# A change to a kernel

A Trainium2 kernel in Tile. Each change is traced through the code before it is run; then its result is given, and at the end why.

## The inputs

From the reference program:

~~~python
D_MODEL = 2048
BATCH = 1
SEQ = 512
DEPTH = 1
D_A = D_MODEL // 2
HEAD_SIZE = 64
N_HEADS_A = D_A // HEAD_SIZE
LORA_W = 64
LORA_A = 64
D_B = D_MODEL // 2
CONV_GROUPS = 16
CONV_WIDTH = 3
N_BRANCH = 2
RMS_EPS = 1e-6
GN_EPS = 64e-5
COLS_A = 3 * D_A + LORA_W + LORA_A
OFF_ZA = COLS_A
OFF_B = OFF_ZA + D_A
OFF_GATE = OFF_B + 4 * D_B
N_IN = OFF_GATE + N_BRANCH * D_MODEL
kernel_name = "hybrid_rwkv7_shortconv_gated_merge"
_drawn_inputs = setup_inputs
def setup_inputs(seed: int = 0) -> dict:
    key = jax.random.key(seed)
    ks = jax.random.split(key, 24)
    L, D = DEPTH, D_MODEL
    nrm = lambda k, s, sc: jax.random.normal(k, s, jnp.float32) * sc
    return {
        "x": nrm(ks[0], (BATCH, SEQ, D), 1.0),
        "c": nrm(ks[1], (BATCH, D), 1.0),
        "ada_w": nrm(ks[2], (L, D, 3 * D), 0.5 * D ** -0.5),
        "ada_b": nrm(ks[3], (L, 3 * D), 0.01),
        "pre_gain": 1.0 + nrm(ks[4], (L, D), 0.05),
        "post_gain": 1.0 + nrm(ks[5], (L, D), 0.05),
        "w_in": nrm(ks[6], (L, D, N_IN), D ** -0.5),
        "mu_shift": jax.random.uniform(ks[7], (L, COLS_A), jnp.float32),
        "w0": nrm(ks[8], (L, D_A), 1.0),
        "w2": nrm(ks[9], (L, LORA_W, D_A), 0.5 * LORA_W ** -0.5),
        "a0": nrm(ks[10], (L, D_A), 0.5),
        "a2": nrm(ks[11], (L, LORA_A, D_A), 0.5 * LORA_A ** -0.5),
        "k_k": 0.85 + nrm(ks[12], (L, D_A), 0.05),
        "k_a": 1.0 + nrm(ks[13], (L, D_A), 0.05),
        "r_k": nrm(ks[14], (L, N_HEADS_A, HEAD_SIZE), 0.1),
        "lnx_gain": 1.0 + nrm(ks[15], (L, D_A), 0.05),
        "lnx_bias": nrm(ks[16], (L, D_A), 0.01),
        "conv_w": nrm(ks[17], (L, CONV_WIDTH, D_B), CONV_WIDTH ** -0.5),
        "p_a": nrm(ks[18], (L, D_A, D), D_A ** -0.5),
        "p_b": nrm(ks[19], (L, D_B, D), D_B ** -0.5),
        "w_out": nrm(ks[20], (L, D, D), D ** -0.5),
    }
def setup_inputs(seed=0):
    import zlib
    import numpy as np
    out = dict(_drawn_inputs(seed))
    spreads = {}
    factors = {'ada_b': 4.421,
     'post_gain': 3.69,
     'w2': 3.985,
     'k_k': 36.959,
     'k_a': 4.656,
     'lnx_gain': 6.495,
     'lnx_bias': 51.062}
    for name, (base, spread) in spreads.items():
        noise = np.random.default_rng([zlib.crc32(name.encode()), seed]).standard_normal(out[name].shape)
        drawn = base * np.exp(spread * noise) if base else spread * noise
        out[name] = __import__('jax').numpy.asarray(drawn.astype(out[name].dtype))
    for name, factor in factors.items():
        out[name] = (out[name] * factor).astype(out[name].dtype)
    return out
~~~

## The kernel

This version passes the check below. Parts that the changes do not touch are left out, as marked.

~~~python
import math
from contextlib import ExitStack
import concourse.bass as bass
import concourse.tile as tile
from concourse import mybir
from concourse._compat import with_exitstack
F32 = mybir.dt.float32
F32R = mybir.dt.float32r
I32 = mybir.dt.int32
AF = mybir.ActivationFunctionType
ALU = mybir.AluOpType
PSUM = bass.MemoryType.PSUM
DRAM = bass.MemoryType.DRAM
P = 128
T = 512
D = 2048
KT = D // P
DA = 1024
NP = DA // P
NH = 2
HS = 64
C = 64
NC = T // C
HB = C // 2
RMS_EPS = 1e-6
GN_EPS = 64e-5
NQ = D // T
DECAY = math.exp(-0.5)
MAGIC = 0x5F3759DF
WAIT = dict(w=9.41, a=1.49, k=5.88, kk=8.64, g0=9.5, g=2.2, inv=80.0, p=2.0, y=2.0, t=1.3, z=1.3, u=2.0,
            s=4.4, n=25.0, b=12.0)
STEP = 0.66
URGENT = 3000
T_R, T_K, T_V, T_LORA, T_ZA, T_BG, T_CG, T_HB, T_ZB, T_GA, T_GB = 0, 8, 16, 24, 25, 33, 41, 49, 57, 65, 81
NT_IN = 97
PRM = {}
# ... lines 37 to 41 left out
NPRM = _n
NY = 3
NYC = 10
NM = 42
NGB, NGA = 16, 12
BANKS = dict(mm=2, pg=2, pc=2, py=1, sm=1)
NR = 4
NTMP = 7
RAW = 4
GROUPS = ((0, 1), (1, 1), (2, 2), (4, 4), (8, 4), (12, 4))
NX = 3
NXY = 0
FIRST = (T_R, T_K, T_V, T_LORA) + tuple(t + i for i in range(NX) for t in (T_CG, T_HB, T_BG, T_ZB))
ND = 8
NPE = 1
LOOK = 3
NADA = 12
AHEAD = 2
KPOOL = 4
KREST = 8
PMOD = 2
PSH = 1
ACOL = 20.0
ASTEP = 7.5
AACC = 5.5
JLATE = 8
ALATE = 10.0
AMOD = 4.0
@with_exitstack
def trunk(ctx: ExitStack, tc: tile.TileContext, xT_d, x_d, prm_d, ada1_d, ada2_d, rows_d, w_d, lora_d, pa_d, pb_d,
          wo_d, out_d):
    nc = tc.nc
    V, A, G, TE, S = nc.vector, nc.scalar, nc.gpsimd, nc.tensor, nc.sync
    cst = ctx.enter_context(tc.tile_pool(name="cst", bufs=1))
    hp = ctx.enter_context(tc.tile_pool(name="hp", bufs=1))
    wp = ctx.enter_context(tc.tile_pool(name="wp", bufs=1))
    ev = ctx.enter_context(tc.tile_pool(name="ev", bufs=1))
    yp = ctx.enter_context(tc.tile_pool(name="yp", bufs=NY))
    dp = ctx.enter_context(tc.tile_pool(name="dp", bufs=2, space=DRAM))
    psp = ctx.enter_context(tc.tile_pool(name="psp", bufs=1, space=PSUM))
    def bank(tag, name, n=T):
        return psp.tile([P, T], F32, tag=tag, bufs=BANKS[tag], name=name)[:, 0:n]
    def yslot(name, dt=F32, pool=yp):
        return pool.tile([P, T], dt, tag="ys", name=name)
    prm = cst.tile([P, NPRM], F32, name="prm")
    A.dma_start(prm, prm_d)
    def pc(name, i, n=1):
        o = PRM[name] + i
        return prm[:, o:o + n]
    ident = cst.tile([P, P], F32, name="ident")
    G.memset(ident, 1.0)
    G.affine_select(ident, ident, [[-1, P]], ALU.is_equal, 0.0, base=0, channel_multiplier=1)
    ones = cst.tile([P, C], F32, name="ones")
    G.memset(ones, 1.0)
    hsum = ev.tile([P, T], F32, tag="cv", bufs=1, name="hsum")[:, 0:P]
# ... lines 97 to 99 left out
    hsumr = cst.tile([P, P], F32R, name="hsumr")
    V.tensor_copy(hsumr, hsum)
    gmask = cst.tile([P, P], F32, name="gmask")
    G.memset(gmask, 1.0)
    for r0 in (0, C):
# ... lines 105 to 107 left out
    twoid = cst.tile([P, C], F32, name="twoid")
    V.tensor_copy(twoid[0:C, :], ident[0:C, 0:C])
    V.tensor_copy(twoid[C:P, :], ident[C:P, C:P])
    omu = cst.tile([P, 25], F32, name="omu")
    V.tensor_scalar(omu, pc("mu", 0, 25), -1.0, 1.0, ALU.mult, ALU.add)
    hw0 = cst.tile([P, 16], F32, name="hw0")
    V.tensor_scalar(hw0, pc("w0", 0, 16), 0.5, None, ALU.mult)
    oka = cst.tile([P, 8], F32, name="oka")
    V.tensor_scalar(oka, pc("ka", 0, 8), -1.0, 1.0, ALU.mult, ALU.add)
    def hslot(name, dt=F32R):
        return hp.tile([P, T], dt, tag="h", bufs=2 * KT, name=name)
    hH, hL = [None] * KT, [None] * KT
    def rsqrt(y, s, u, it=3):
        V.tensor_scalar(y.bitcast(I32), s.bitcast(I32), 1, None, ALU.logical_shift_right)
        V.tensor_scalar(y.bitcast(I32), y.bitcast(I32), -1, MAGIC, ALU.mult, ALU.add)
        for _ in range(it):
            V.tensor_tensor(u, y, y, ALU.mult)
            V.scalar_tensor_tensor(u, u, -0.5, s, ALU.mult, ALU.mult)
            V.scalar_tensor_tensor(y, u, 1.5, y, ALU.add, ALU.mult)
    def split(H, L, src, eng=G):
        A.activation(H, src, AF.Copy)
        eng.tensor_tensor(L, src, H.bitcast(F32), ALU.subtract)
    def quarter(src, name):
        raw = wp.tile([P, 4, P], F32, tag="raw", bufs=RAW, name=f"raw_{name}")
        S.dma_start(raw, src)
        H = wp.tile([P, 4, P], F32R, tag="wH", bufs=4, name=f"wH_{name}")
        L = wp.tile([P, 4, P], F32R, tag="wL", bufs=4, name=f"wL_{name}")
        split(H, L, raw)
        return H, L
    def three(ps, wH, wL, xH, xL, start, stop):
        TE.matmul(ps, wH, xH, start=start, stop=False)
        TE.matmul(ps, wH, xL, start=False, stop=False)
        TE.matmul(ps, wL, xH, start=False, stop=stop)
    def product(ps, src, rH, rL, name):
        n = len(rH)
        for q in range(n // 4):
            H, L = quarter(src(q), f"{name}_{q}")
            for i in range(4):
                k = 4 * q + i
                three(ps, H[:, i, :], L[:, i, :], rH[k], rL[k], k == 0, k == n - 1)
# ... lines 148 to 169 left out
    def evac_z(ps, name):
        th = ev.tile([P, T], F32, tag="th", bufs=1, name=f"th_{name}")
        A.activation(th, ps, AF.Tanh, scale=0.5)
        o = yslot(name)
        V.scalar_tensor_tensor(o, th, 1.0, ps, ALU.add, ALU.mult)
        return o
    cs = cst.tile([P, KT], F32, name="cs")
# ... lines 177 to 181 left out
    gp = mixers.enter_context(tc.tile_pool(name="gp", bufs=1 + NX))
    for i in range(1 + NX):
        g4 = gp.tile([P, 4, T], F32, tag="Gm", name=f"firsts{i}")
        first.update({t: g4[:, k, :] for k, t in enumerate(FIRST[4 * i:4 * i + 4])})
    yb_s = dp.tile([NP, P, T], F32, tag="yb", bufs=1, name="yb_s")
    hold = {}
    def use_cg(i, ps):
        cg = ev.tile([P, T], F32, tag="cv", bufs=1, name=f"cg{i}")
        A.activation(cg, ps, AF.Copy)
        hold["cg", i] = cg
    def use_hb(i, ps):
        u = ev.tile([P, T], F32, tag="u", bufs=1, name=f"u{i}")
        V.tensor_tensor(u, ps, hold.pop(("cg", i)), ALU.mult)
        v = ev.tile([P, T], F32, tag="cv", bufs=1, name=f"cv{i}")
        A.activation(v, u, AF.Copy, scale=pc("cw", 16 + i))
        V.scalar_tensor_tensor(v[:, 1:T], u[:, 0:T - 1], pc("cw", 8 + i), v[:, 1:T], ALU.mult, ALU.add)
        V.scalar_tensor_tensor(v[:, 2:T], u[:, 0:T - 2], pc("cw", i), v[:, 2:T], ALU.mult, ALU.add)
        hold["cv", i] = v
    def use_bg(i, ps):
        V.tensor_tensor(hold["cv", i], ps, hold["cv", i], ALU.mult)
    def use_zb(i, ps):
        yb = evac_z(ps, f"yb{i}")
        V.scalar_tensor_tensor(yb, hold.pop(("cv", i)), 0.5, yb, ALU.mult, ALU.mult)
        S.dma_start(yb_s[i], yb)
    USES = ((T_CG, use_cg), (T_HB, use_hb), (T_BG, use_bg), (T_ZB, use_zb))
    with tc.tile_pool(name="ap", bufs=1) as ap:
# ... lines 208 to 210 left out
        cpad = ap.tile([P, KT, 32], F32, name="cpad")
        G.memset(cpad, 0.0)
        V.tensor_copy(cpad[:, :, 0:1], cs.unsqueeze(2))
        ab1 = ap.tile([P, KT], F32, name="ab1")
        V.tensor_scalar(ab1, pc("ab", KT, KT), 1.0, None, ALU.add)
        ada, accs, ready, found = {}, {}, set(), []
        def part(j, kk):
            return ada[j][kk // 4][:, kk % 4, :], cs[:, kk:kk + 1]
        def fetch(j):
            ada[j] = [ap.tile([P, 4, 2 * P], F32, tag="ada", bufs=NADA, name=f"ada{j}_{i}") for i in range(4)]
            for i in (2, 3, 0, 1):
                S.dma_start(ada[j][i], ada1_d[j][:, 4 * i:4 * i + 4, :])
        def columns(j):
            nd = ND if j >= NPE else 0
            p4 = bank("sm", f"p4_{j}", 2 * P)
            order = list(range(8, KT)) + list(range(nd, 8))
            for i, kk in enumerate(order):
                if i == 8:
                    yield
                g = 32 * (i % 4)
                TE.matmul(p4[g:g + 32, :], cpad[:, kk, :], part(j, kk)[0], start=(i < 4), stop=(i >= len(order) - 4),
                          tile_position=(0, g))
            acc = [ap.tile([P, 2 * P], F32, tag=f"acc{i}", bufs=3, name=f"acc{j}_{i}") for i in range(2 if nd else 1)]
            accs[j] = acc[0]
            if nd:
                for kk in range(nd):
                    t = acc[(kk + 1) % 2]
                    if kk < 2:
                        V.tensor_scalar(t, *part(j, kk), None, ALU.mult)
                    else:
                        V.scalar_tensor_tensor(t, *part(j, kk), t, ALU.mult, ALU.add)
                V.tensor_tensor(acc[0], acc[0], acc[1], ALU.add)
                V.tensor_tensor(acc[0], acc[0], p4, ALU.add)
            else:
                V.tensor_copy(acc[0], p4)
        def modulate(j):
            pm = bank("py", f"pm{j}", 2)
            for i in range(2):
                TE.matmul(pm[:, i:i + 1], accs[j][:, i * P:(i + 1) * P], ones[:, 0:1], start=True, stop=True)
            md = ap.tile([P, 2], F32, tag="md", bufs=2, name=f"md{j}")
            V.tensor_scalar(md[:, 1:2], pm[:, 1:2], ab1[:, j:j + 1], pc("pre", j), ALU.add, ALU.mult)
            V.tensor_tensor(md[:, 0:1], pm[:, 0:1], pc("ab", j), ALU.add)
            xs = ap.tile([P, T], F32, tag="t", bufs=3, name=f"xs{j}")
            V.scalar_tensor_tensor(xs, xT[j], md[:, 1:2], found[0], ALU.mult, ALU.mult)
            hH[j], hL[j] = hslot(f"hH{j}"), hslot(f"hL{j}")
            A.activation(hH[j], xs, AF.Identity, bias=md[:, 0:1])
            V.scalar_tensor_tensor(hL[j], xs, md[:, 0:1], hH[j].bitcast(F32), ALU.add, ALU.subtract)
        blocks = [(k0, n, FIRST[t0:t0 + 4 // n]) for k0, n in GROUPS for t0 in range(0, len(FIRST), 4 // n)
                  if k0 < KREST or t0 < 4]
        loaded = []
        def load():
            if len(loaded) == len(blocks):
                return
            k0, n, ts = blocks[len(loaded)]
            nm = f"{k0}_{ts[0]}"
            raw = wp.tile([P, 4, P], F32, tag="raw", bufs=RAW, name=f"fraw{nm}")
            ts = sorted(ts)
            step = ts[1] - ts[0] if n < 4 else 1
            (S if len(loaded) < AHEAD else A).dma_start(
                raw.rearrange("p (i k) c -> p i k c", k=n),
                w_d[ts[0]:ts[-1] + 1:step, k0 // 4, :, k0 % 4:k0 % 4 + n, :].rearrange("i p k c -> p i k c"))
            H = wp.tile([P, 4, P], F32R, tag="wH", bufs=4, name=f"fH{nm}")
            L = wp.tile([P, 4, P], F32R, tag="wL", bufs=4, name=f"fL{nm}")
            split(H, L, raw)
            loaded.append((H, L, {t: n * i for i, t in enumerate(ts)}))
        fetch(0)
        for _ in range(AHEAD):
# ... lines 278 to 280 left out
        def rms():
            pss = bank("py", "pss")
            for k in range(KT):
                sq = ap.tile([P, T], F32, tag="t", bufs=3, name=f"sq{k}")
# ... lines 285 to 287 left out
            sums = ap.tile([P, T], F32, tag="t", bufs=3, name="sums")
            A.activation(sums, pss, AF.Copy)
            yield
            pst = bank("pc", "pst", 4)
            for i in range(4):
                TE.matmul(pst[:, i:i + 1], sums[:, i * P:(i + 1) * P], ones[:, 0:1], start=True, stop=True)
            yield
            with tc.high_priority():
                ms = ap.tile([P, 3, 4], F32, name="ms")
                V.tensor_scalar(ms[:, 0], pst, 1.0 / (32 * D), RMS_EPS, ALU.mult, ALU.add)
                rsqrt(ms[:, 1], ms[:, 0], ms[:, 2])
                rsb = ap.tile([P, 4, P], F32, tag="t", bufs=3, name="rsb")
                V.tensor_copy(rsb, ms[:, 1].unsqueeze(2).to_broadcast([P, 4, P]))
                psr = bank("py", "psr").rearrange("p (a b) -> p a b", a=4)
                for i in range(4):
                    TE.matmul(psr[:, i, :], rsb[:, i, :], ident, start=True, stop=True)
                rstd = ap.tile([P, T], F32, name="rstd")
                V.tensor_copy(rstd, psr.rearrange("p a b -> p (a b)"))
                found.append(rstd)
        def firsts():
            for b, (k0, n, ts) in enumerate(blocks):
                H, L, at = loaded[b]
                load()
                for t in ts:
                    ps = bank(("mm", "pg", "pc")[FIRST.index(t) % 3], f"fps{k0}_{t}")
                    for k in range(n):
                        while k0 + k not in ready:
                            yield True
                        three(ps, H[:, at[t] + k, :], L[:, at[t] + k, :], hH[k0 + k], hL[k0 + k], k == 0, k == n - 1)
                        yield
                    if 0 < k0 <= KPOOL and FIRST.index(t) % PMOD < PSH:
                        s = ap.tile([P, T], F32, tag="s", bufs=2, name=f"fs{k0}_{t}")
                        A.activation(s, ps, AF.Copy)
                        G.tensor_tensor(first[t], first[t], s, ALU.add)
                    elif k0:
                        V.tensor_tensor(first[t], ps, first[t], ALU.add)
                    else:
                        A.activation(first[t], ps, AF.Copy)
        start = {}
        for j in range(KT):
            start["c", j] = ACOL + ASTEP * j - (2.0 if j < NPE else 0)
            start["m", j] = start["c", j] + (AACC if j < JLATE else ALATE)
            start["h", j] = start["m", j] + AMOD
        todo = sorted(start, key=lambda e: start[e])
        todo.remove(("c", 0))
        now, stream = start[todo[0]], firsts()
        with tc.manual_schedule(engines={mybir.EngineType.PE}):
            with tc.high_priority(offset=URGENT // 2):
                c0, r0 = columns(0), rms()
                for g in (r0, r0, c0, c0, r0):
                    next(g, None)
            fetch(LOOK)
            while stream or todo:
                while todo and (start[todo[0]] <= now or not stream):
                    what, j = todo.pop(0)
                    if what == "c":
                        with tc.high_priority(offset=URGENT // 2):
                            list(columns(j))
                        if j + LOOK < KT:
                            fetch(j + LOOK)
                        now += 1.25
                    elif what == "m":
                        with tc.high_priority(offset=URGENT):
                            modulate(j)
                        now += 0.3
                    else:
                        ready.add(j)
                if stream:
                    try:
                        if next(stream):
                            now = max(now, start[todo[0]])
                        else:
                            now += STEP
                    except StopIteration:
                        stream = None
    early = [("b", j, T_GB + j) for j in range(NGB)] + [("a", j, T_GA + j) for j in range(NGA)]
    gate_s = {e[:2]: k for k, e in enumerate(early)}
    th_s = dp.tile([len(early), P, T], F32, tag="th", bufs=1, name="th_s")
    ya_s = dp.tile([NP, P, T], F32, tag="ya", bufs=1, name="ya_s")
    with tc.tile_pool(name="rp", bufs=1) as rp:
        def tmp(name, dt=F32):
            return rp.tile([P, T], dt, tag="t", bufs=NTMP, name=name)
        def c3(t):
            return t.rearrange("p (c t) -> p c t", c=NC)
        def within(ps, w, H, L):
            TE.matmul(ps, w, H, start=True, stop=False)
            TE.matmul(ps, w, L, start=False, stop=True)
        def lerp(dst, ps, i):
            m = ev.tile([P, T], F32, tag="th", bufs=1, name=f"lm{i}")
            A.activation(m, ps, AF.Copy, scale=pc("mu", i))
            V.scalar_tensor_tensor(dst[:, 1:T], ps[:, 1:T], omu[:, i:i + 1], m[:, 0:T - 1], ALU.mult, ALU.add)
            V.tensor_scalar(dst[:, 0:1], ps[:, 0:1], omu[:, i:i + 1], None, ALU.mult)
        keep = rp.tile([P, NC // 2, C], F32, name="keep")
        G.memset(keep, 1.0)
        G.memset(keep[:, :, 0:1], 0.0)
        la = tmp("la")
        lerp(la, first[T_LORA], T_LORA)
        A.activation(la[0:HS, :], la[0:HS, :], AF.Tanh)
        twin = tmp("twin")
        S.dma_start(twin[HS:P, :], la[0:HS, :])
        S.dma_start(twin[0:HS, :], la[HS:P, :])
        laH = [rp.tile([P, T], F32R, name=f"laH{i}") for i in range(2)]
        laL = rp.tile([P, T], F32R, name="laL")
        wz = rp.tile([P, 2, P], F32R, name="wz")
        halves = (slice(0, HS), slice(HS, P))
        for i, b in enumerate(halves):
            A.activation(laH[i][b, :], la[b, :], AF.Copy)
            G.tensor_tensor(laL[b, :], la[b, :], laH[i][b, :].bitcast(F32), ALU.subtract)
            A.activation(wz[halves[1 - i], i], ident[halves[1 - i], :], AF.Copy, scale=0.0)
            A.activation(laH[i][halves[1 - i], :], twin[halves[1 - i], :], AF.Copy)
        def lowrank(ps, w, i):
            TE.matmul(ps, w, laH[i], start=True, stop=False)
            TE.matmul(ps, wz[:, i], laL, start=False, stop=True)
        def small(name):
            return bank("sm", f"ps_{name}")
        def prepare(j, got, out):
            n = f"_{j}"
            wa = rp.tile([P, 2, P], F32R, tag="wa", name="wa" + n)
            raw = tmp("raw" + n).rearrange("p (a b c) -> p a b c", a=2, b=2)
            S.dma_start(raw[:, 0], lora_d[j])
            for i, b in enumerate(halves):
                o = halves[1 - i]
                A.activation(wa[b, i], raw[b, 0, i], AF.Copy)
                A.activation(wz[b, i], raw[b, 0, i], AF.Copy)
                A.activation(raw[o, 1, i].bitcast(F32R), raw[o, 0, i], AF.Copy)
                G.tensor_tensor(wa[o, i], raw[o, 0, i], raw[o, 1, i], ALU.subtract)
            yield 0, WAIT["w"]
            psw = small("w" + n)
            lowrank(psw, wa[:, 0], 0)
            lw = tmp("lw" + n)
            A.activation(lw, psw, AF.Tanh, bias=hw0[:, j:j + 1], scale=0.5)
            V.tensor_scalar(lw, lw, -0.5 * DECAY, -0.5 * DECAY, ALU.mult, ALU.add)
            cum3 = c3(lw)
# ... lines 421 to 423 left out
            dec = rp.tile([P, NC, C + 1], F32, tag="dec", name="dec" + n)
            G.memset(dec[:, :, 0:1], 1.0)
            A.activation(dec[:, :, 1:C + 1], cum3, AF.Exp)
            A.activation(lw, lw, AF.Exp, scale=-1.0)
            end = rp.tile([P, NC], F32, tag="end", bufs=2, name="end" + n)
            A.activation(end.unsqueeze(2), dec[:, :, C:C + 1], AF.Copy)
            yield 0.5, WAIT["a"]
            psa = small("a" + n)
            lowrank(psa, wa[:, 1], 1)
            a = tmp("a" + n)
            A.activation(a, psa, AF.Tanh, bias=hw0[:, 8 + j:9 + j], scale=0.5)
            V.tensor_scalar(a, a, 0.5, 0.5, ALU.mult, ALU.add)
            while "k" not in got:
                yield 0, 0
            kr = got["k"]
            sq = tmp("sq" + n)
            A.activation(sq, kr, AF.Square, scale=pc("kk", j))
            sH, sL = tmp("sH" + n, F32R), tmp("sL" + n, F32R)
            split(sH, sL, sq)
            yield 0.5, WAIT["k"]
            psk = small("k" + n)
            within(psk, hsumr, sH, sL)
            V.tensor_scalar(sq, psk, 1e-24, None, ALU.max)
            kk = tmp("kk" + n)
            rsqrt(kk, sq, tmp("ku" + n))
            V.scalar_tensor_tensor(kk, kr, pc("kk", j), kk, ALU.mult, ALU.mult)
            u = tmp("u" + n)
            G.tensor_scalar(u, a, pc("ka", j), oka[:, j:j + 1], ALU.mult, ALU.add)
            V.tensor_tensor(kr, kr, u, ALU.mult)
            yield 0.5, WAIT["kk"]
            while "r" not in got or at["chain"] < j - 1:
                yield 0, 0
            rr, vv = got["r"], got["v"]
            AR = rp.tile([P, NC, P], F32, tag="AR", bufs=2, name="AR" + n)
            BK = blocks_of(j)
            V.tensor_tensor(a, kk, a, ALU.mult)
            for h, b in enumerate(halves):
                o = halves[1 - h]
                V.scalar_tensor_tensor(AR[b, :, b], c3(kk)[b], -1.0, dec[b, :, 0:C], ALU.mult, ALU.mult)
                V.tensor_tensor(BK[b, :, 0, b], c3(a)[b], cum3[b], ALU.mult)
                V.tensor_tensor(AR[b, :, o], c3(rr)[b], dec[b, :, 1:C + 1], ALU.mult)
                V.tensor_tensor(BK[b, :, 1, b], c3(kr)[b], cum3[b], ALU.mult)
            V.scalar_tensor_tensor(kr, rr, pc("rk", j), kr, ALU.mult, ALU.mult)
            bHL = tmp("bH" + n, F32R), tmp("bL" + n, F32R)
            split(*bHL, kr)
            out.update(AR=AR, end=end, vpad=got["vpad"])
            at["ops"] = j + 1
# ... lines 471 to 473 left out
            bon = rp.tile([P, T], F32, tag="bon", bufs=2, name="bon" + n)
# ... lines 475 to 477 left out
        BKs = [rp.tile([P, NC, 2, P], F32, name="BK0"), gp.tile([P, NC, 2, P], F32, tag="Gm", name="BK1")]
        GG = rp.tile([P, 2, NC, P], F32, name="GG0")
        XB = rp.tile([P, NC, P], F32, name="XB")
        SB = rp.tile([P, 2, P], F32, name="SB")
        UB = rp.tile([P, P], F32, name="UB")
# ... lines 483 to 485 left out
        def room_of(name, zero=False):
            if name not in rooms:
                rooms[name] = gp.tile([P, 2, NC, P], F32, tag="Gm", name=name)
                if zero:
                    G.memset(rooms[name], 0.0)
            return rooms[name][:, 0], rooms[name][:, 1]
        def blocks_of(j):
            if j == 1:
                G.memset(BKs[1], 0.0)
            return BKs[j % 2]
        def invert(j, AR, out, **_):
            n = f"_{j}"
            yield 0, WAIT["g0"]
            GB, GK = room_of("GG") if j % 2 else (GG[:, 0], GG[:, 1])
            BK = BKs[j % 2]
            for c0 in (0, 4):
                for i, g in enumerate((GB, GK)):
                    pg = four("pg", f"pg{n}_{c0}_{i}")
                    for k in range(4):
# ... lines 505 to 507 left out
            NB = NH * NC * 2
            s1 = dp.tile([NH * NC, 2, HB, HB], F32, tag="s1", name="s1" + n)
# ... lines 510 to 513 left out
            M = rp.tile([P, NC * P], F32, tag="M", name="M" + n)
            wide = lambda r: M[r:r + NB].rearrange("p (a b) -> p a b", a=HB)
            part = lambda i, h: M[blk[h][1], i * NC * HB:(i + 1) * NC * HB].rearrange("p (c t) -> p c t", c=NC)
            X, XT = wide(0), wide(C)
            S.dma_start(X, s1.rearrange("q b s t -> (q b) s t"))
            G.memset(M[0:NB, 0:NC * P:HB + 1], 1.0)
            for s in range(HB - 1):
                m = HB - 1 - s
                w = rp.tile([P, 16 * 16], F32, tag="invt", name=f"invt{n}_{s}")
# ... lines 523 to 527 left out
            s2 = dp.tile([NH * NC, 2, HB, HB], F32, tag="s2", name="s2" + n)
            S.dma_start(s2.rearrange("q b t j -> (q b) t j"), X)
            V.tensor_copy(XT, X.rearrange("p t j -> p j t"))
            s3 = dp.tile([NH * NC, 2, HB, HB], F32, tag="s3", name="s3" + n)
# ... lines 532 to 537 left out
            def lower(name, left, right):
                ps = [bank("pg", f"{name}{h}{n}", NC * HB).rearrange("p (c t) -> p c t", c=NC) for h in range(NH)]
                for c in range(NC):
                    for h in range(NH):
                        l, r = left(h, c), right(h, c)
                        row = h * C + (HB if name == "py" else 0)
                        TE.matmul(ps[h][blk[h][1], c, :], l, r, start=True, stop=True,
                                  tile_position=(row, h * C + HB))
                return ps
# ... lines 547 to 555 left out
        def four(tag, name):
            return bank(tag, name).rearrange("p (a b) -> p a b", a=4)
        def chunks(j, AR, GB, GK, bon, end, vpad, za, **_):
            n = f"_{j}"
            VB, YB = room_of("VY", True)
            Z, Kt = room_of("ZK")
            BK = BKs[j % 2]
# ... lines 563 to 593 left out
            for c in range(NC):
# ... lines 595 to 601 left out
                for b in halves:
                    A.activation(UB[b, b], o1[b, b], AF.Copy)
                if 0 < c < NC - 1:
                    A.activation(S1, S0, AF.Copy, scale=end[:, c:c + 1])
                yield 0.45, WAIT["u"]
                if c < NC - 1:
                    TE.matmul(o2, Kt[:, c, :], VB[:, c, :], start=True, stop=False)
                TE.matmul(o2, Z[:, c, :], UB, start=(c == NC - 1), stop=True)
                if c < NC - 1:
                    for b in halves:
                        e = end[b, c:c + 1]
                        if c:
                            V.scalar_tensor_tensor(S1[b, b], o2[b, b], e, S1[b, b], ALU.mult, ALU.add)
                        else:
                            V.tensor_scalar(S1[b, b], o2[b, b], e, None, ALU.mult)
                if c % 4 == 3:
                    for h in range(NH):
                        b, o = halves[h], halves[1 - h]
                        A.activation(yt[o, c - 3:c + 1, :], p1[o, :, b], AF.Copy)
                        V.tensor_tensor(yt[o, c - 3:c + 1, :], p2[o, :, b], yt[o, c - 3:c + 1, :], ALU.add)
                yield 0.45, WAIT["s"]
            at["chain"] = j + 1
            st = rp.tile([P, 4, NC], F32, tag="st", name="st" + n)
            m, s, rs, ru = (st[:, i, :] for i in range(4))
            V.tensor_reduce(m, yt, mybir.AxisListType.X, ALU.add)
            V.tensor_scalar(m, m, 1.0 / HS, None, ALU.mult)
            V.tensor_tensor(yt, yt, m.unsqueeze(2).to_broadcast([P, NC, C]), ALU.subtract)
            sq = tmp("ysq" + n).rearrange("p (c v) -> p c v", c=NC)
            A.activation(sq, yt, AF.Square)
# ... lines 631 to 633 left out
            for h in range(NH):
                b, o = halves[h], halves[1 - h]
                V.tensor_tensor(YB[o, :, b], yt[o], rs[o].unsqueeze(2).to_broadcast([C, NC, C]), ALU.mult)
            yield 0.0, WAIT["n"]
            yps = bank("pc", "y" + n)
            for c in range(NC):
                TE.matmul(yps[:, c * C:(c + 1) * C], YB[:, c, :], twoid, start=True, stop=True)
            y = tmp("y" + n)
            A.activation(y, yps, AF.Identity, bias=pc("lb", j), scale=pc("lg", j))
            G.tensor_tensor(y, y, bon, ALU.add)
            yield 1.8, 0.0
# ... lines 645 to 650 left out
        def col(t, name, use, k0=0):
            ps = bank("mm", f"ps_{name}")
            for q in range(k0 // 4, KT // 4):
                H, L = quarter(w_d[t, q], f"{name}_{q}")
                for i in range(4):
                    k = 4 * q + i
                    three(ps, H[:, i, :], L[:, i, :], hH[k], hL[k], k == k0, k == KT - 1)
                    if k < KT - 1:
                        yield
            with tc.high_priority(offset=URGENT // 2):
                use(ps)
            yield
        za, rkv, ops = {}, [dict() for _ in range(NP)], [dict() for _ in range(NP)]
        def use_rkv(j, t, ps):
            if t // NP == 2:
                pad = rp.tile([P, T + 2 * C], F32, tag="v", bufs=2, name=f"v{t}")
                d = pad[:, C:C + T]
            else:
                d = rp.tile([P, T], F32, tag="rk", bufs=2, name=f"rk{t}")
            lerp(d, ps, t)
            if t // NP == 2:
                G.memset(pad[:, 0:C], 0.0)
                G.memset(pad[:, C + T:], 0.0)
                rkv[j]["vpad"] = pad
            rkv[j]["rkv"[t // NP]] = d
        def use_conv(i, t, f, ps):
            if i < NX:
                V.tensor_tensor(first[t], ps, first[t], ALU.add)
                ps = first[t]
            f(i, ps)
            if NXY <= i < NX and f is use_zb:
                at["extra"] += 1
        def use_za(j, ps):
            za[j] = evac_z(ps, f"za{j}")
        def use_gate(k, ps):
            th = yslot(f"th{k}")
            A.activation(th, ps, AF.Tanh, scale=0.5)
            S.dma_start(th_s[k], th)
        for t in (T_K, T_V, T_R):
            use_rkv(0, t, first[t])
        triples = [(j, t) for j in range(1, NP) for t in (T_K, T_V, T_R)]
        convs = [(t + i, f, i) for i in list(range(NXY, NX)) + list(range(NXY)) + list(range(NX, NP)) for t, f in USES]
        gates = list(range(NP))
        waiting = list(early)
        turned, begun = set(), {0}
        at = {"ops": 0, "inv": 0, "chunks": 0, "extra": 0, "turned": 0, "chain": 0}
        def room(j):
            return at["ops"] >= j and (j < NR - 2 or j - (NR - 2) in turned)
        def main():
            while triples or convs or gates or waiting:
                if triples and at["extra"] == NX - NXY and (triples[0][1] != T_K or room(triples[0][0])):
                    j, t = triples.pop(0)
                    begun.add(j)
                    yield from col(t + j, f"c{t + j}", lambda ps: use_rkv(j, t + j, ps))
                elif gates and gates[0] <= at["chunks"] + (0 if convs else 1):
                    j = gates.pop(0)
                    yield from col(T_ZA + j, f"c{T_ZA + j}", lambda ps: use_za(j, ps))
                elif convs:
                    t, f, i = convs.pop(0)
                    yield from col(t, f"c{t}", lambda ps: use_conv(i, t, f, ps), KREST if i < NX else 0)
                elif waiting:
                    b, j, t = waiting.pop(0)
                    yield from col(t, f"c{t}", lambda ps: use_gate(gate_s[b, j], ps))
                else:
                    yield True
        def side(name, behind, make):
            for j in range(NP):
                while not behind(j):
                    yield 0, 0
                yield from make(j)
                at[name] = j + 1
        drive(main(), [
            [side("chunks", lambda j: at["inv"] > j and "bon" in ops[j], lambda j: chunks(j, za=za, **ops[j])),
             0.0, URGENT],
            [side("inv", lambda j: at["ops"] > j,
                  lambda j: invert(j, out=ops[j], **ops[j])), 0.0, 0],
            [side("ops", lambda j: j in begun, lambda j: prepare(j, rkv[j], ops[j])), 0.0, 0]])
    mixers.close()
    with tc.tile_pool(name="mp", bufs=1) as mp, tc.tile_pool(name="yc", bufs=NYC) as yc:
        def mslot(name, dt=F32):
            return mp.tile([P, T], dt, tag="ms", bufs=NM, name=name)
        def gated(j, tg, p_d, yH, yL, name):
            if (name, j) in gate_s:
                th = ev.tile([P, T], F32, tag=("th", "cv")[j % 2], bufs=1, name=f"th_{name}{j}")
                S.dma_start(th, th_s[gate_s[name, j]])
            else:
                ps1 = bank("mm", f"pg_{name}{j}")
                product(ps1, lambda q: w_d[tg + j, q], hH, hL, f"g{name}{j}")
                th = ev.tile([P, T], F32, tag="th", bufs=1, name=f"th_{name}{j}")
                A.activation(th, ps1, AF.Tanh, scale=0.5)
            ps2 = bank("pg", f"py_{name}{j}")
            product(ps2, lambda q: p_d[j, q], yH, yL, f"p{name}{j}")
            return th, ps2
        bHL = [(mslot(f"bH{i}", F32R), mslot(f"bL{i}", F32R)) for i in range(NP)]
        for i in range(NP):
            yb = yslot(f"yb{i}", pool=yc)
            S.dma_start(yb, yb_s[i])
            split(*bHL[i], yb, V)
        bH, bL = zip(*bHL)
        gg = [mslot(f"gg{n}") for n in range(NQ)]
        onesr = mp.tile([P, P], F32R, name="onesr")
        for i in range(2):
            V.tensor_copy(onesr[:, i * C:(i + 1) * C], ones)
        def gate_part(n, kk, slot):
            sl = slice(n * T, (n + 1) * T)
            row = slot(f"gr{n}_{kk}")
            S.dma_start(row, ada2_d[kk, :, sl])
            if kk:
                V.scalar_tensor_tensor(gg[n], row, cs[:, kk:kk + 1], gg[n], ALU.mult, ALU.add)
            else:
                V.tensor_scalar(gg[n], row, cs[:, 0:1], None, ALU.mult)
        def gate_row(n, slot):
            sl = slice(n * T, (n + 1) * T)
            pg = bank("pg", f"pgate{n}")
            gH, gL = slot(f"gH{n}", F32R), slot(f"gL{n}", F32R)
            split(gH, gL, gg[n], V)
            TE.matmul(pg, onesr, gH, start=True, stop=False)
            TE.matmul(pg, onesr, gL, start=False, stop=True)
            for i, op in ((0, ALU.add), (1, ALU.mult)):
                row = slot(f"row{n}_{i}")
                S.dma_start(row, rows_d[i:i + 1, sl].to_broadcast([P, T]))
                V.tensor_tensor(gg[n], gg[n] if i else pg, row, op)
        def gate_parts(n, slot):
            for _ in range(n):
                if parts:
                    e = parts.pop(0)
                    gate_part(e // KT, e % KT, slot)
                    if e % KT == KT - 1:
                        gate_row(e // KT, slot)
        parts = list(range(NQ * KT))
        mr = [None] * KT
        for j in range(KT):
            th, ps2 = gated(j, T_GB, pb_d, bH, bL, "b")
            mr[j] = mslot(f"m{j}")
            V.scalar_tensor_tensor(mr[j], th, 1.0, ps2, ALU.add, ALU.mult)
            gate_parts(3, lambda name, dt=F32: yslot(name, dt, yc))
        aH, aL = [], []
        for i in range(NP):
            if i < NP - 1:
                ya = ev.tile([P, T], F32, tag=("cv", "u")[i % 2], bufs=1, name=f"ya{i}")
                S.dma_start(ya, ya_s[i])
            else:
                ya = za[i]
            H = yslot(f"aH{i}", F32R, yc)
            L = yslot(f"aL{i}", F32R) if i < NY - 1 else mslot(f"aL{i}", F32R)
            split(H, L, ya, V)
            aH.append(H)
            aL.append(L)
        mH, mL = [], []
        for j in range(KT):
            th, ps2 = gated(j, T_GA, pa_d, aH, aL, "a")
            V.scalar_tensor_tensor(th, th, 1.0, ps2, ALU.add, ALU.mult)
            m = ev.tile([P, T], F32, tag="u", bufs=1, name=f"mm{j}")
            G.tensor_tensor(m, th, mr[j], ALU.add)
            H, L = mslot(f"mH{j}", F32R), mslot(f"mL{j}", F32R)
            A.activation(H, m, AF.Copy, scale=0.5)
            V.scalar_tensor_tensor(L, m, 0.5, H.bitcast(F32), ALU.mult, ALU.subtract)
            mH.append(H)
            mL.append(L)
            gate_parts(4, mslot)
        o = [[None] * NQ for _ in range(4)]
        ssq = cst.tile([P, 4, NQ], F32, name="ssq")
        def wo(n, k, last):
            raw = mslot(f"wo{n}_{k}") if last else wp.tile([P, T], F32, tag="raw", bufs=RAW, name=f"wo{n}_{k}")
            S.dma_start(raw, wo_d[k, :, n * T:(n + 1) * T])
            if last:
                H, L = hslot(f"oH{k}"), hslot(f"oL{k}")
            else:
                H = wp.tile([P, T], F32R, tag="wH", bufs=4, name=f"oH{n}_{k}")
                L = wp.tile([P, T], F32R, tag="wL", bufs=4, name=f"oL{n}_{k}")
            split(H, L, raw, V if last else G)
            return H, L
        def osum(i, n, ps):
            sq = ev.tile([P, T], F32, tag="th", bufs=1, name=f"osq{i}_{n}")
            A.activation(sq, ps, AF.Square, accum_out=ssq[:, i, n:n + 1])
        def omm(ps, i, k, W):
            m0 = slice(i * P, (i + 1) * P)
            three(ps, mH[k][:, m0], mL[k][:, m0], W[0], W[1], k == 0, k == KT - 1)
        for n in range(NQ - 1):
            tags = ("pc", "pc", "py", "sm") if n % 2 == 0 else ("mm", "mm", "pg", "pg")
            pso = [bank(tags[i], f"po{n}_{i}") for i in range(4)]
            for k in range(KT):
                W = wo(n, k, False)
                for i in range(4):
                    omm(pso[i], i, k, W)
            for i in range(4):
                o[i][n] = yslot(f"o{i}_{n}", pool=yc if n < 2 else yp)
                osum(i, n, pso[i])
                V.tensor_tensor(o[i][n], pso[i], gg[n], ALU.mult)
        Ws = [wo(NQ - 1, k, True) for k in range(KT)]
        for i in range(4):
            rs = cst.tile([P, 4], F32, tag="rs", bufs=2, name=f"ors{i}")
            V.tensor_reduce(rs[:, 0:1], ssq[:, i, 0:NQ - 1], mybir.AxisListType.X, ALU.add)
            V.tensor_scalar(rs[:, 0:1], rs[:, 0:1], D * RMS_EPS, None, ALU.add)
            xr = [mslot(f"xr{i}_{n}") for n in range(NQ)]
            for n in range(NQ):
                S.dma_start(xr[n], x_d[i * P:(i + 1) * P, n * T:(n + 1) * T])
            ps = bank(("mm", "pg")[i % 2], f"pl{i}")
            for k in range(KT):
                omm(ps, i, k, Ws[k])
            osum(i, NQ - 1, ps)
            og = ev.tile([P, T], F32, tag=("u", "cv")[i % 2], bufs=1, name=f"ol{i}")
            A.activation(og, ps, AF.Copy)
            G.tensor_tensor(og, og, gg[NQ - 1], ALU.mult)
            V.tensor_scalar(rs[:, 1:2], ssq[:, i, NQ - 1:NQ], rs[:, 0:1], 1.0 / D, ALU.add, ALU.mult)
            rsqrt(rs[:, 2:3], rs[:, 1:2], rs[:, 3:4])
            A.activation(o[i][0], o[i][0], AF.Copy, scale=rs[:, 2:3])
            G.tensor_tensor(xr[0], o[i][0], xr[0], ALU.add)
            o[i][NQ - 1] = og
            for n in (1, 2, 3, 0):
                if n:
                    V.scalar_tensor_tensor(xr[n], o[i][n], rs[:, 2:3], xr[n], ALU.mult, ALU.add)
                S.dma_start(out_d[i * P:(i + 1) * P, n * T:(n + 1) * T], xr[n])
_INS = ["xT", "x", "prm", "ada1", "ada2", "rows", "w", "lora", "pa", "pb", "wo"]
def _lay(x, c, ada_w, ada_b, pre_gain, post_gain, w_in, mu_shift, w0, w2, a0, a2, k_k, k_a, r_k, lnx_gain, lnx_bias,
         conv_w, p_a, p_b, w_out):
    import numpy as np
    def cols(v):
        return np.asarray(v).reshape(-1, P).T
    def quarters(w):
        w = np.asarray(w)
        k, n = w.shape
        return w.reshape(k // T, 4, P, n // P, P).transpose(3, 0, 2, 1, 4)
    ada = np.asarray(ada_w)[0]
    ab = np.asarray(ada_b)[0]
    return {
# ... lines 877 to 881 left out
        "ada2": ada[:, 2 * D:].reshape(KT, P, D),
        "rows": np.stack([ab[2 * D:], np.asarray(post_gain)[0]]),
        "w": quarters(np.asarray(w_in)[0]),
        "lora": np.stack([np.tile(np.asarray(v)[0], (2, 1)).reshape(P, NP, P) for v in (w2, a2)], axis=2).transpose(
# ... lines 886 to 890 left out
def kernel(**inputs):
# ... lines 892 to 899 left out
    for name in _INS:
        a = _np.ascontiguousarray(laid[name])
        arrays[f"in_{name}_dram"] = a
        args.append(nc.dram_tensor(f"in_{name}_dram", a.shape, _mybir.dt.from_np(a.dtype), kind="ExternalInput").ap())
    args.append(nc.dram_tensor("out_0_dram", (T, D), _mybir.dt.float32, kind="ExternalOutput").ap())
    with _tile.TileContext(nc) as tc:
        trunk(tc, *args)
    r = _run(nc, [arrays], core_ids=[0])
    return r.results[0]["out_0_dram"].reshape(1, T, D)
~~~

## The check

Each version is built for the chip and then run in the instruction-level simulator with its race detector on. The run must end, and the outputs must be finite and agree with the reference within bounds. A version can fail by a data race, a semaphore race, a deadlock, NaN or inf, wrong values, a read of memory that it has not written, or a refusal by the build. The simulator fills memory that was never written with NaN and refuses most reads of bytes that still belong to an earlier tile. Tile gives a tile its slot at its first write; tiles of one tag take their slots in the order in which the code first writes them, while other ready work may be reordered; a deadlock over slots is found when the kernel is built. The race detector takes semaphore waits and drains, with what follows from them, as order. Queue order serves between TensorE's matmuls and transposes, except in the row-tile case below; on another engine it does not order a compute instruction's write after an earlier compute instruction's read, whatever the distance. It also counts as data races, when nothing orders them, two engines on one PSUM bank and 32-partition quadrant, reads included; two matmuls from different row tiles of one tiling mode into one bank and quadrant; and two Pool instructions in which different Q7 cores both read or both write the same 16 partitions, the cores being counted from each operand's start partition. A wait on an engine's compute instruction covers its earlier compute instructions. Most reads of SBUF or PSUM bytes last written under another tensor's name are refused, padding included.

## Change 1, to the kernel above

~~~diff
--- before.py
+++ after.py
@@ -360,7 +360,7 @@
                             now += STEP
                     except StopIteration:
                         stream = None
-    early = [("b", j, T_GB + j) for j in range(NGB)] + [("a", j, T_GA + j) for j in range(NGA)]
+    early = [("b", j, T_GB + j) for j in range(NGB)] + [("a", j, T_GA + j) for j in range(KT - NGA, KT)]
     gate_s = {e[:2]: k for k, e in enumerate(early)}
     th_s = dp.tile([len(early), P, T], F32, tag="th", bufs=1, name="th_s")
     ya_s = dp.tile([NP, P, T], F32, tag="ya", bufs=1, name="ya_s")
@@ -729,18 +729,24 @@
     with tc.tile_pool(name="mp", bufs=1) as mp, tc.tile_pool(name="yc", bufs=NYC) as yc:
         def mslot(name, dt=F32):
             return mp.tile([P, T], dt, tag="ms", bufs=NM, name=name)
+        def tanh_gate(j, tg, name, slot):
+            ps1 = bank("mm", f"pg_{name}{j}")
+            product(ps1, lambda q: w_d[tg + j, q], hH, hL, f"g{name}{j}")
+            th = slot(f"th_{name}{j}")
+            A.activation(th, ps1, AF.Tanh, scale=0.5)
+            return th
         def gated(j, tg, p_d, yH, yL, name):
-            if (name, j) in gate_s:
+            if (name, j) in held:
+                th = held.pop((name, j))
+            elif (name, j) in gate_s:
                 th = ev.tile([P, T], F32, tag=("th", "cv")[j % 2], bufs=1, name=f"th_{name}{j}")
                 S.dma_start(th, th_s[gate_s[name, j]])
             else:
-                ps1 = bank("mm", f"pg_{name}{j}")
-                product(ps1, lambda q: w_d[tg + j, q], hH, hL, f"g{name}{j}")
-                th = ev.tile([P, T], F32, tag="th", bufs=1, name=f"th_{name}{j}")
-                A.activation(th, ps1, AF.Tanh, scale=0.5)
+                th = tanh_gate(j, tg, name, lambda nm: ev.tile([P, T], F32, tag="th", bufs=1, name=nm))
             ps2 = bank("pg", f"py_{name}{j}")
             product(ps2, lambda q: p_d[j, q], yH, yL, f"p{name}{j}")
             return th, ps2
+        held = {("a", 0): tanh_gate(0, T_GA, "a", mslot)}
         bHL = [(mslot(f"bH{i}", F32R), mslot(f"bL{i}", F32R)) for i in range(NP)]
         for i in range(NP):
             yb = yslot(f"yb{i}", pool=yc)
@@ -751,39 +757,45 @@
         onesr = mp.tile([P, P], F32R, name="onesr")
         for i in range(2):
             V.tensor_copy(onesr[:, i * C:(i + 1) * C], ones)
-        def gate_part(n, kk, slot):
-            sl = slice(n * T, (n + 1) * T)
-            row = slot(f"gr{n}_{kk}")
-            S.dma_start(row, ada2_d[kk, :, sl])
+        rows, gates = {}, {}
+        def gate_load(e):
+            rows[e] = mslot(f"gr{e}")
+            S.dma_start(rows[e], ada2_d[e % KT, :, e // KT * T:(e // KT + 1) * T])
+        def gate_add(e):
+            n, kk = e // KT, e % KT
             if kk:
-                V.scalar_tensor_tensor(gg[n], row, cs[:, kk:kk + 1], gg[n], ALU.mult, ALU.add)
+                V.scalar_tensor_tensor(gg[n], rows.pop(e), cs[:, kk:kk + 1], gg[n], ALU.mult, ALU.add)
             else:
-                V.tensor_scalar(gg[n], row, cs[:, 0:1], None, ALU.mult)
-        def gate_row(n, slot):
-            sl = slice(n * T, (n + 1) * T)
-            pg = bank("pg", f"pgate{n}")
-            gH, gL = slot(f"gH{n}", F32R), slot(f"gL{n}", F32R)
-            split(gH, gL, gg[n], V)
+                V.tensor_scalar(gg[n], rows.pop(e), cs[:, 0:1], None, ALU.mult)
+        def gate_split(n):
+            gates[n] = mslot(f"gH{n}", F32R), mslot(f"gL{n}", F32R), mslot(f"row{n}_0"), mslot(f"row{n}_1")
+            for i in range(2):
+                S.dma_start(gates[n][2 + i], rows_d[i:i + 1, n * T:(n + 1) * T].to_broadcast([P, T]))
+            split(gates[n][0], gates[n][1], gg[n], V)
+        def gate_row(n):
+            pg = bank("sm" if n < NQ - 1 else "mm", f"pgate{n}")
+            gH, gL, r0, r1 = gates.pop(n)
             TE.matmul(pg, onesr, gH, start=True, stop=False)
             TE.matmul(pg, onesr, gL, start=False, stop=True)
-            for i, op in ((0, ALU.add), (1, ALU.mult)):
-                row = slot(f"row{n}_{i}")
-                S.dma_start(row, rows_d[i:i + 1, sl].to_broadcast([P, T]))
-                V.tensor_tensor(gg[n], gg[n] if i else pg, row, op)
-        def gate_parts(n, slot):
-            for _ in range(n):
-                if parts:
-                    e = parts.pop(0)
-                    gate_part(e // KT, e % KT, slot)
-                    if e % KT == KT - 1:
-                        gate_row(e // KT, slot)
-        parts = list(range(NQ * KT))
+            V.tensor_tensor(gg[n], pg, r0, ALU.add)
+            V.tensor_tensor(gg[n], gg[n], r1, ALU.mult)
+        def gate_step(i):
+            for e in (2 * i - 2, 2 * i - 1):
+                if 0 <= e < NQ * KT:
+                    gate_add(e)
+            for e in (2 * i, 2 * i + 1):
+                if e < NQ * KT:
+                    gate_load(e)
+            if i % 8 == 2 and i > 8:
+                gate_split(i // 8 - 1)
+            if i % 8 == 4 and i > 8:
+                gate_row(i // 8 - 1)
         mr = [None] * KT
         for j in range(KT):
             th, ps2 = gated(j, T_GB, pb_d, bH, bL, "b")
             mr[j] = mslot(f"m{j}")
             V.scalar_tensor_tensor(mr[j], th, 1.0, ps2, ALU.add, ALU.mult)
-            gate_parts(3, lambda name, dt=F32: yslot(name, dt, yc))
+            gate_step(j)
         aH, aL = [], []
         for i in range(NP):
             if i < NP - 1:
@@ -796,8 +808,8 @@
             split(H, L, ya, V)
             aH.append(H)
             aL.append(L)
-        mH, mL = [], []
-        for j in range(KT):
+        mH, mL = [None] * KT, [None] * KT
+        for i, j in enumerate((1, 0) + tuple(range(2, KT))):
             th, ps2 = gated(j, T_GA, pa_d, aH, aL, "a")
             V.scalar_tensor_tensor(th, th, 1.0, ps2, ALU.add, ALU.mult)
             m = ev.tile([P, T], F32, tag="u", bufs=1, name=f"mm{j}")
@@ -805,9 +817,8 @@
             H, L = mslot(f"mH{j}", F32R), mslot(f"mL{j}", F32R)
             A.activation(H, m, AF.Copy, scale=0.5)
             V.scalar_tensor_tensor(L, m, 0.5, H.bitcast(F32), ALU.mult, ALU.subtract)
-            mH.append(H)
-            mL.append(L)
-            gate_parts(4, mslot)
+            mH[j], mL[j] = H, L
+            gate_step(KT + i)
         o = [[None] * NQ for _ in range(4)]
         ssq = cst.tile([P, 4, NQ], F32, name="ssq")
         def wo(n, k, last):
@@ -833,6 +844,8 @@
                 W = wo(n, k, False)
                 for i in range(4):
                     omm(pso[i], i, k, W)
+                if n == 0 and k < 5:
+                    gate_step(2 * KT + k)
             for i in range(4):
                 o[i][n] = yslot(f"o{i}_{n}", pool=yc if n < 2 else yp)
                 osum(i, n, pso[i])
@@ -850,8 +863,7 @@
                 omm(ps, i, k, Ws[k])
             osum(i, NQ - 1, ps)
             og = ev.tile([P, T], F32, tag=("u", "cv")[i % 2], bufs=1, name=f"ol{i}")
-            A.activation(og, ps, AF.Copy)
-            G.tensor_tensor(og, og, gg[NQ - 1], ALU.mult)
+            V.tensor_tensor(og, ps, gg[NQ - 1], ALU.mult)
             V.tensor_scalar(rs[:, 1:2], ssq[:, i, NQ - 1:NQ], rs[:, 0:1], 1.0 / D, ALU.add, ALU.mult)
             rsqrt(rs[:, 2:3], rs[:, 1:2], rs[:, 3:4])
             A.activation(o[i][0], o[i][0], AF.Copy, scale=rs[:, 2:3])
~~~

### Trace

**Step 1. Hunks in order.**
- `early`: the stored "a" gates become j = 4..15 instead of 0..11. `gate_s` and `th_s` keep 28 entries.
- `tanh_gate`, `held`, `gated`: the gate code is factored out. Gate ("a", 0) is computed first, in bank tag `mm`, into an `ms` slot.
- `gate_load/add/split/row/step`: rows move to `ms` slots and are loaded one step before use. `pgate` moves from `pg` to `sm` (n < 3) or `mm` (n = 3).
- First loop: `gate_step(j)`.
- Second loop: order 1, 0, 2..15, with `mH`, `mL` indexed by j and `gate_step(KT + i)`.
- Output loop, n = 0: `gate_step(32..36)`.
- Last loop: `og` is one Vector product from PSUM. The Scalar copy and the Pool product go.

**Step 2. Are the gate indices covered?**
`range(KT - NGA, KT)` is 4..15, twelve entries, each paired with `T_GA + j`. With 16 "b" entries this gives 28, the first dimension of `th_s`. `use_gate(gate_s[b, j], ps)` and the reload `th_s[gate_s[name, j]]` share the dictionary. Gate a0 comes from `held`; 1, 2 and 3 are computed. All 16 are covered once.

**Step 3. Names and closures.**
`held` is assigned before the first call of `gated`, and `tanh_gate` does not read it. `gates` was the list that `main` consumes. It is rebound to a dictionary only after the `drive(main(), ...)` call and `mixers.close()`. `main` loops `while triples or convs or gates or waiting`, so its work is over if `drive` exhausts it; `drive` is left out, but later code already needs all its results (`za[7]`, `th_s`). `rows` does not clash with `rows_d`.

**Step 4. Does `gate_step` cover each row once, in order?**
- i = 0: e = -2, -1 are skipped; 0 and 1 load.
- i = 1: adds 0, 1 (e = 0 initialises `gg[0]`); loads 2, 3.
- i = 8: adds 14, 15, which completes n = 0.
- i = 10: split 0. i = 12: row 0.
- i = 18, 26, 34: splits 1, 2, 3, whose last adds fall at 16, 24, 32. Rows follow at 20, 28, 36.
- i = 31: adds 60, 61; loads 62, 63. i = 32: adds 62, 63; no load remains.

The calls run 0..15, 16..31 and 32..36, since `n == 0 and k < 5` gives k = 0..4. `gg[0]` is final at step 12, before its use after n = 0; `gg[3]` at step 36, before the last loop. The slices `e // KT * T` and `e % KT` equal the old ones. Add and multiply rows keep their order, as `gates[n][2 + i]` is unpacked to `r0, r1`.

**Step 5. `ms` slots in the first loop (42).**
`held` 1, `bHL` 16, `mr` up to 16, two rows, and `gg[0]`, `gg[1]` written by step 9. At j = 15 this is 1 + 16 + 16 + 2 + 2 = 37. At step 10: 1 + 16 + 11 + 2 + 2 + 4 = 36. It fits.

**Step 6. `ms` slots in the second loop: can the queue of first writes lock?**
After iteration i ≥ 1, live are: `gg`, six `aL` (two of eight sit in `yp`), 15 - i of `mr`, 2(i + 1) of `mH`/`mL`, two rows, and four gate tiles during a split.

At i = 10 (step 26): `gg` 4 + 6 + 5 + 22 + rows 2 = 39. The split then writes row2_0, row2_1, gH, gL: 43 wanted. gL must wait for a slot. Rows 52 and 53 are freed by `gate_add` of step 27, which needs no new `ms` slot because `gg[3]` got its slot at step 25. It is other ready work and may go ahead. gL gets a slot.

**Step 7. Following the shortage on.**
At i = 11, `m11` frees `mr[11]`. Before `mH[11]`: `gg` 4 + 6 + `mr` 4 + 22 + gates 4 = 40 once rows 52 and 53 are added, so H and L reach 42. Row 54 waits for `mr[12]`, whose release needs only the `pg` product, the `th` reload and `u` (`m11` is free after L). Row 55 waits for `gate_add(54)` or for `gate_row(2)`, which frees four; its bank `sm` is free after pgate1. Neither needs a new `ms` tile.

At i = 14: before L14, 28 + 1 + 6 + 4 + 2 = 41 plus H14 = 42. L14 waits for `gate_add(58)`, which is ready. Row 60 brings the count to 42; row 61 waits for `gate_add(60)`, or for the products of j = 15, which release all `aL`. These use `raw`, `wH`, `wL` and `pg`, not `ms`. Before H15 the `aL` are gone: 30 + 4 + 2 = 36. The shortage costs time and closes no cycle.

**Step 8. `ms` slots after that.**
At step 34: 32 + 4 + 4 = 40. The final `wo` raws and `xr` then share six slots, as the printed `NM` leaves once the gate tiles are released by `gate_row(3)`; raws are freed by `split`, `xr` by the output DMA.

**Step 9. PSUM tags.**
pgate0..2 in `sm` are each released by the Vector add, and pgate2 is first written before `po0_3` claims the single `sm` bank. pgate3 would have to wait there for `po0_3`, which is live at step 36, but it uses `mm`: `bank("sm" if n < NQ - 1 else "mm", ...)`. For n = 0 the outputs sit in `pc, pc, py, sm`, so `mm` is open, and po1 comes later. The two `onesr` matmuls form one start/stop group covering the whole bank.

**Step 10. Does the new `og` collide with `osum`?**
Scalar reads `ps` for the square, and Vector now reads the same bank for `og`. By the Trainium skill's PSUM page, simultaneous reads by two engines collide. Both accesses go through one tile, whose same-bank accesses by two engines Tile serialises. The operand rule also holds: `ps` is the only PSUM input and `gg[3]` is in SBUF, with fp32 output. `og` is fully written before the `xr[3]` update.

**Step 11. Held gate and reordered loop.**
`th_a0` is fully written by Tanh, then updated in place with `ps2`, one PSUM input. Order 1, 0 uses `mr[j]`, `mH[j]` and `mL[j]` by index, so all 16 entries exist when `omm` reads them. `ev` tag `th` is used for 1, 2, 3 in turn, each freed by its `m`.

**Step 12. Writers and other pools.**
Each row tile is filled by a full [128, 512] DMA; gH and gL by `split`. `yc` now holds eight `yb`, then eight `aH`, then eight `o`, within 10. No pool grows.

**Step 13. Weighing.**
The riskiest access is the `ms` allocation at steps 26 to 31, where demand exceeds 42. It is closed by `gate_add`, which only reads rows and updates an already placed `gg[n]`, and by `gate_row(2)`, which frees four. The two-engine bank read is closed by Tile's ordering within a tile. No fault is found; the forecast is that the version passes, with a small remainder for the slot pressure.

Verdict before the run: it passes the check (chance of passing: 88 in 100).

### Result

The version passed the check.

## Why change 1 passed

A near version deadlocked:

~~~text
DeadlockException: Deadlock detected!
Tile ya3_12609 (needed by I-12610, InstDMACopy from kernel.py::803) is waiting for a slot of tag 'u' of pool 'ev' (bufs=1); all of that tag's slots are held by ya1_12597.
Tile aL1_12600 (needed by I-12602, InstTensorTensor from kernel.py::129) is waiting for a slot of tag 'ys' of pool 'yp' (bufs=3); all of that tag's slots are held by aL0_12594, th_a0_11771, za7_9866.
Tile ya6_12627 (needed by I-12628, InstDMACopy from kernel.py::803) is waiting for a slot of tag 'cv' of pool 'ev' (bufs=1); all of that tag's slots are held by ya4_12615.
[cut]
~~~

From that version to this one:

~~~diff
--- before.py
+++ after.py
@@ -747,5 +747,5 @@
             product(ps2, lambda q: p_d[j, q], yH, yL, f"p{name}{j}")
             return th, ps2
-        held = {("a", 0): tanh_gate(0, T_GA, "a", yslot)}
+        held = {("a", 0): tanh_gate(0, T_GA, "a", mslot)}
         bHL = [(mslot(f"bH{i}", F32R), mslot(f"bL{i}", F32R)) for i in range(NP)]
         for i in range(NP):
~~~

The tight place is tag `ys` of pool `yp`, with `NY = 3`. Through the `aL` loop `za7` holds one slot, because `ya = za[i]` is read only at i = 7. `L = yslot(f"aL{i}", F32R) if i < NY - 1 else mslot(...)` needs two more, for `aL0` and `aL1`. That makes three, so nothing else may live there. `held = {("a", 0): tanh_gate(0, T_GA, "a", mslot)}` keeps the early gate out.

With `yslot` the gate is a fourth tile. The message lists the holders as `aL0`, `th_a0`, `za7`, with `aL1` waiting. None can leave: `th_a0` waits for its product, and `aL0` for products that take every `aL`. `za7` waits for the last `split`. That one is blocked: `ya1` cannot leave `u` before `aL1` is made, so `ya3` cannot load. `aL7` comes after `aL3` in the first writes of `ms`. The message shows the `ya3` wait; the last link is read from the code and the rule that a tag's first writes keep code order.

In `ms` the gate is one of at most 38 tiles in the first loop, counted in code order, against `NM = 42`. The later shortage clears through `gate_add` and `gate_row(2)`.

The trace in hindsight. The forecast was right. Steps 5 to 7 decided it: step 5's 37 still counts `bHL`, which the product of j = 15 releases, and the first loop's peak in code order is 38, at `mr[12]`; the other recounts agree, 36 at step 10, 43 wanted at step 26, then 40 and 42, 41 and 42, and 36. Step 8's 40 agrees too; its six spare slots are the count just after `gate_row(3)`, and they rise towards nine as `gg[0]` to `gg[2]` are last read for `o[i][n]`, so the six is on the safe side. 

The gap is `yp`. Step 6 notes that "two of eight sit in `yp`" and step 5 counts the held gate in `ms`, but no step adds `za7` and finds all three slots taken. Step 13 therefore ranks the `ms` shortage as riskiest and passes over the place where the near version locked.

Step 3 rested partly on the left-out `drive`. The pass settles the slot doubts of steps 6 to 9 for the build; it settles nothing about a chip.

To carry over. When a change computes a tile early and holds it across a later loop, count every long-lived tile in the pool it is drawn from, including one released only by that loop's last trip, against that tag's `bufs`.
